# A change to a kernel

A Trainium2 kernel in raw Bass. Each change is traced through the code before it is run; then its result is given, and at the end why.

## The inputs

From the reference program:

~~~python
D_MODEL = 1024
BATCH = 1
SEQ = 512
DEPTH = 1
HEAD_DIM = 64
N_FOX_HEADS = 8
N_SB_HEADS = 8
FOX_WIDTH = N_FOX_HEADS * HEAD_DIM
SB_WIDTH = N_SB_HEADS * HEAD_DIM
MIX_WIDTH = FOX_WIDTH + SB_WIDTH
IN_COLS = 3 * FOX_WIDTH + 3 * SB_WIDTH + N_FOX_HEADS
Q_BLOCK = 128
N_MEM = 256
N_MEM_HEADS = 4
MEM_HEAD_DIM = D_MODEL // N_MEM_HEADS
D_FF = ((8 * D_MODEL // 3 + 255) // 256) * 256
CONV_WIDTH = 3
EPS = 1e-6
DEPTH_2 = 2
CHUNK = 64
N_A = DEPTH_2 // 2
N_B = DEPTH_2 - N_A
GMLP_BLOCK = 128
GATE_DIM = 2 * D_MODEL
A_GROUPS = 8
A_GROUP_DIM = GATE_DIM // A_GROUPS
B_HEADS = 8
QK_NOPE = 128
QK_ROPE = 64
V_HEAD = 128
Q_LORA = 384
KV_LORA = 256
ROPE_THETA = 10000.0
D_FF_2 = 4 * D_MODEL
_drawn_inputs = setup_inputs
def setup_inputs(seed=0):
    out = dict(first_inputs(seed))
    for name, value in second_inputs(seed + 1).items():
        if name != "x":
            out[name + "_2"] = value
    return out
def setup_inputs(seed=0):
    import zlib
    import numpy as np
    out = dict(_drawn_inputs(seed))
    spreads = {}
    factors = {'fox_out_g': 4.748,
     'sb_out_g': 4.637,
     'xattn_norm_g': 8.0,
     'mem_norm_g': 8.0,
     'ffn_norm_g': 4.35,
     'conv_b': 4.477,
     'a_ln_v_g_2': 4.817,
     'a_ln_v_b_2': 8.0,
     'b_q_norm_g_2': 8.0,
     'kv_src_norm_g_2': 4.44,
     'kv_a_norm_g_2': 3.653}
    for name, (base, spread) in spreads.items():
        noise = np.random.default_rng([zlib.crc32(name.encode()), seed]).standard_normal(out[name].shape)
        drawn = base * np.exp(spread * noise) if base else spread * noise
        out[name] = __import__('jax').numpy.asarray(drawn.astype(out[name].dtype))
    for name, factor in factors.items():
        out[name] = (out[name] * factor).astype(out[name].dtype)
    return out
~~~

## The kernel

This version passes the check below. Parts that the changes do not touch are left out, as marked.

~~~python
from contextlib import ExitStack, contextmanager
import numpy as np
import concourse.bass as bass
from concourse import mybir
F32 = mybir.dt.float32
F32R = mybir.dt.float32r
I32 = mybir.dt.int32
ALU = mybir.AluOpType
ACT = mybir.ActivationFunctionType
AX = mybir.AxisListType
P = 128
S = 512
D = 1024
KT = D // P
TT = S // P
NMEM = 256
MT = NMEM // P
# ... lines 18 to 24 left out
NOPE, ROPE, VH = 128, 64, 128
# ... lines 26 to 30 left out
COLS = 256
GRAN = 256
VECTORS = [
# ... lines 34 to 39 left out
COLUMN = {}
# ... lines 41 to 43 left out
        COLUMN[_name] = _at
        _at += _rows
NVEC = _at
# ... lines 47 to 49 left out
    def at(self, value):
        return value if self.reg is None else self.reg * self.per + value
# ... lines 52 to 61 left out
def weight_stream(w):
# ... lines 63 to 67 left out
    def rows(name, granule, stride=0):
# ... lines 69 to 89 left out
    def kv_heads(c):
        v = w["kv_w_b_2"].rearrange("(k p) n -> p k n", p=P)
        return SLOT, 8, lambda raw, i: [(raw.rearrange("p (k n) -> p k n", k=2), v[:, :, 1024 * c:1024 * c + 1024])], 0
    def mlp(up, down):
        u = lambda g, s=0: columns(up, COLS * g, stride=s)
        d = lambda g, s=0: rows(down, g, stride=s)
        return [u(0), u(1), ("loop", 7, [d(0, 4), u(2, 512), d(1, 4), u(3, 512)]), d(14), d(15)]
# ... lines 97 to 105 stand in the diff
                [columns("w_mkv", COLS * c, tiles=1) for c in range(4, 8)])
    out += [rows("w_out", c) for c in range(4)]
    out += [columns("w_mq", COLS * c) for c in range(4)] + [rows("w_mo", c) for c in range(4)]
    out += [g(0), v(0), g(1), v(1), ("loop", 4, [d(0, 4), g(2, 512), v(2, 512), d(1, 4), g(3, 512), v(3, 512)]),
            d(8), g(10), v(10), d(9), d(10)]
    out += [columns("a_w_in_2", GATE + COLS * c) for c in range(8)]
    out += [("tiles", 4)] + [columns("a_w_in_2", COLS * c) for c in range(8)]
    out += [("tiles", 2)]
    for c in range(8):
        out += [("tiles", 2)] * (c < 7) + [rows("a_w_out_2", c)]
    out += mlp("w1_0", "w2_0")
    out += [columns("b_w_q_a_2", 0), columns("b_w_q_a_2", 256, n=128, tiles=1)]
# ... lines 118 to 122 left out
def build(nc, w, out, stop=99):
    x_in, mem_in = w["x"], w["mem"]
    freq = nc.inline_tensor(np.tile((np.float32(10000.0) ** (-np.arange(0, ROPE, 2, dtype=np.float32)
                                    / np.float32(ROPE))).astype(np.float32), 4).reshape(P, 1), name="inv_freq")
    with ExitStack() as ctx:
        def sb(name, shape, dt=F32):
            return ctx.enter_context(nc.sbuf_tensor(name, shape, dt))
        def sem(name):
            return ctx.enter_context(nc.semaphore(name))
# ... lines 132 to 135 left out
        h_hi = sb("h_hi", [P, KT, S], F32R)
        h_lo = sb("h_lo", [P, KT, S], F32R)
        g_hi = sb("g_hi", [P, 4, S], F32R)
        g_lo = sb("g_lo", [P, 4, S], F32R)
        vec = sb("vec", [P, NVEC])
        ident = sb("ident", [P, P])
        ones = sb("ones", [P, P])
# ... lines 143 to 145 left out
        rstd = sb("rstd", [P, 3, S])
        rstd_col = sb("rstd_col", [P, 12])
        small = sb("small", [P, 48])
        biases = sb("biases", [P, 2, P])
        arena = sb("arena", [P, 21504])
        def at(start, *shape):
            n = int(np.prod(shape))
            v = arena[:, start:start + n]
# ... lines 154 to 164 stand in the diff
        mem_k, mem_v = at(12288, KT, NMEM), at(14336, MT, D)
        mem_q = at(0, KT, S)
# ... lines 167 to 173 stand in the diff
        bs_all, ws_t, ws_sum, ws_stage = at(16384, 8, P), at(17408, 8, P), at(18432, 8, P), at(8192, 8, P)
        lat_q, lat_kv, lat_sq = at(0, 3, S), at(1536, 2, S), at(4096, 5, S)
        mla_q, mla_k, mla_v, mla_qr = at(0, 8, S), at(4096, 8, S), at(8192, TT, 1024), at(12288, 8, S)
        rope_k, rope_t = at(18432, S), at(18944, S)
        ang, turns, pos_i = at(20480, S), at(20992, S), at(6656, S)
        rope_a, rope_b = at(20480, S), at(20992, S)
        y_final, out_stage = at(4096, KT, S), at(8192, TT, D)
# ... lines 181 to 186 stand in the diff
        tile_bank, s_bank, pt_bank, o_bank = bank[0:4], bank[4:6], bank[6], bank[7]
# ... lines 188 to 194 stand in the diff
        consts = sem("consts")
        w_loaded = [sem("w_loaded0"), sem("w_loaded1")]
        w_hi_done = sem("w_hi_done")
        w_split = sem("w_split")
        pool_gate = sem("pool_gate")
        act_gate = sem("act_gate")
        tile_full = sem("tile_full")
        tile_taken = sem("tile_taken")
        vec_t = sem("vec_t")
        hi_done = sem("hi_done")
        h_ready = sem("h_ready")
        g_ready = sem("g_ready")
        sq_done = sem("sq_done")
        acc_ready = sem("acc_ready")
        stat_full = sem("stat_full")
        std_done = sem("std_done")
        own = sem("own")
        act_own = sem("act_own")
        act_out = sem("act_out")
        t_made = sem("t_made")
        s_full = sem("s_full")
        s_masked = sem("s_masked")
        s_taken = sem("s_taken")
        p_ready = sem("p_ready")
        pt_full = sem("pt_full")
        pt_taken = sem("pt_taken")
        pv_done = sem("pv_done")
        o_taken = sem("o_taken")
        c_ready = sem("c_ready")
        gm_ready = sem("gm_ready")
        out_ready = sem("out_ready")
        stored = sem("stored")
# ... lines 227 to 230 left out
        def gain(name, i=0):
            c = COLUMN[name] + i
            return vec[:, bass.ds(c, 1)]
        UNITS = [(h, i) for h in range(8) for i in range(TT)]
        MEM_UNITS = [(h, i) for h in range(MEM_HEADS) for i in range(TT)]
        GROUP = {"fox": 2 * TT, "sb": 2 * TT, "mem": 2, "mla": TT}
        def keys(kind, i):
            return NMEM if kind == "mem" else P * (i + 1)
        stream = weight_stream(w)
        block = ctx.enter_context(nc.Block())
# ... lines 241 to 251 stand in the diff
                    sp.dma_start(dst, src).then_inc(w_loaded[slot], 16)
                chunk.n += 1
            for item in stream:
                if item[0] == "tiles":
                    continue
                if item[0] == "loop":
                    with loop(sp, item[1], [(chunk, len(item[2]))]) as i:
# ... lines 259 to 262 left out
            sp.wait_ge(out_ready, KT)
            sp.dma_start(out.rearrange("(t p) n -> p t n", p=P), out_stage).then_inc(stored, 16)
            sp.wait_ge(stored, 16)
        @block.gpsimd
        def _(pool):
            def in_turn(n, ins):
                ins.then_inc(consts, 1)
# ... lines 270 to 288 left out
            chunk, tile, loads = Count(), Count(), [Count(), Count()]
            ends = [0, 0]
            def split(item):
                size, tiles, parts, used = item
# ... lines 293 to 303 left out
                nc.gpsimd.tensor_tensor(hi, src, one, ALU.mult).then_inc(w_hi_done, 1)
                chunk.n += 1
                pool.wait_ge(w_hi_done, chunk.at(chunk.n))
# ... lines 307 to 309 left out
            for item in stream:
                if item[0] == "tiles":
                    tile.n += item[1]
                elif item[0] == "loop":
                    each, tiles, entry = len(item[2]), sum(c[1] for c in item[2]), list(ends)
# ... lines 315 to 323 left out
        def _(pe):
            chunk, tile, h_n, g_n, stats = Count(), Count(), Count(), Count(), Count()
            unit, group = Count(), Count()
            def wait_chunk():
                pe.wait_ge(w_split, chunk.at(chunk.n + 1))
# ... lines 329 to 335 left out
            def split_sum(dst, stationary, moving, arrive=None, part=None):
                n = len(stationary)
                for k in part or range(n):
                    (a_hi, a_lo), (b_hi, b_lo) = stationary[k], moving[k]
                    if arrive is not None:
                        pe.wait_ge(h_ready, arrive + k + 1)
# ... lines 342 to 370 left out
            def back(granule, tiles=range(KT), in_h=False):
                p = granule % 2
                if tiles[0] == 0:
                    wait_chunk()
                    if in_h:
                        pe.wait_ge(h_ready, h_n.n + 2)
                        h_n.n += 2
                    else:
                        pe.wait_ge(g_ready, g_n.at(g_n.n + 2))
                        g_n.n += 2
                moving = h_tiles(2, 2 * granule) if in_h else \
                    [(g_hi[:, 2 * p + k, :], g_lo[:, 2 * p + k, :]) for k in range(2)]
                for n in tiles:
                    dst = next_bank()
# ... lines 385 to 405 stand in the diff
                    full(last)
            def attention(kind, units, scores, values, n_after=lambda s: None):
                n = len(units)
                per = GROUP[kind]
                first, first_group = unit.n, group.n
                pe.wait_ge(tile_taken, tile.n)
                for s in range(n + 3):
                    if s < n:
# ... lines 414 to 417 left out
                        scores(h, i, s_bank[u % 2][:, 0:keys(kind, i)]).then_inc(s_full, 1)
# ... lines 419 to 428 left out
                    if 0 <= s - 3 < n:
# ... lines 430 to 435 left out
                        if (s - 3) % per == per - 1:
                            group.n += 1
                    n_after(s)
                unit.n += n
            def several(ops):
                for j, (dst, a, b, first, last) in enumerate(ops):
# ... lines 442 to 456 stand in the diff
                    wait_chunk()
                dst = next_bank()[:, 0:NMEM] if quarter == 0 else tile_bank[tile.n % 4][:, 0:NMEM]
                last = split_sum(dst, w_tiles(KT, slice(P * j, P * j + P)), mem_tiles(),
# ... lines 460 to 462 left out
                if s % 8 == 7:
                    chunk.n += 1
            def mem_values_of(s):
                t, half = s % 4 // 2, s % 2
# ... lines 467 to 484 left out
                                 pt[:, P * k:P * k + P], k == 0, k == i) for k in range(i + 1)])
            by_feature(arrive=h_n.n)
            h_n.n += KT
# ... lines 488 to 496 stand in the diff
            stat(sq_fox[:, 0, :])
            for c in range(3):
                by_feature()
# ... lines 500 to 529 left out
            if stop > 2:
# ... lines 531 to 536 left out
                per = [(chunk, 6), (tile, 24), (g_n, 4)]
# ... lines 538 to 540 left out
                        by_feature()
                        by_feature()
                back(8)
                by_feature()
# ... lines 545 to 555 stand in the diff
                    by_token()
                pe.wait_ge(gm_loaded, 16 * 2)
                for half in range(2):
                    b = next_bank()
                    for g in range(4):
                        last = nc.tensor.transpose(b[:, P * g:P * g + P], ws_stage[:, 4 * half + g, :], ident[:])
                    full(last)
                for half in range(2):
# ... lines 564 to 584 left out
            def mlp():
# ... lines 586 to 597 left out
            if stop > 5:
# ... lines 599 to 607 left out
                pe.wait_ge(h_ready, h_n.n + 5)
# ... lines 609 to 645 left out
            for t in range(TT):
                for half in range(2):
                    n_out = 2 * t + half
                    if t == 0:
                        pe.wait_ge(h_ready, h_n.n + 4 * half + 4)
# ... lines 651 to 660 left out
        def _(dve):
            V = nc.vector
            tile, hi_n, g_n, h_n, mine, stats, acts, made = (Count() for _ in range(8))
            sq_n, unit, group = Count(), Count(), Count()
            def keep_order(ins):
                ins.then_inc(own, 1)
                mine.n += 1
            def settle():
                dve.wait_ge(own, mine.at(mine.n))
            def take(fn):
                dve.wait_ge(tile_full, tile.at(tile.n + 1))
                b = tile_bank[tile.n % 4]
                fn(b).then_inc(tile_taken, 1)
                tile.n += 1
            def low_half(lo, hi, src, scale, ready):
                dve.wait_ge(hi_done, hi_n.at(hi_n.n + 1))
                hi_n.n += 1
                if scale is None:
                    V.tensor_tensor(lo, src, hi.bitcast(F32), ALU.subtract).then_inc(ready, 1)
# ... lines 680 to 686 stand in the diff
                g_n.n += 1
# ... lines 688 to 695 stand in the diff
                    m = n // 2
                    ins = V.tensor_tensor(s[:, 0:m, :], s[:, 0:m, :], s[:, n - m:n, :], ALU.add)
                    n -= m
                    if n > 1:
                        keep_order(ins)
                        settle()
                ins.then_inc(acc_ready, 1)
            def finish_rstd(row, col=None):
                stats.n += 1
                dve.wait_ge(std_done, stats.n)
                ins = V.reciprocal(row, row)
                if col is not None:
                    keep_order(ins)
                    ins = V.reciprocal(col, col)
                keep_order(ins)
                settle()
            def back_tile(n):
                take(lambda b: V.tensor_tensor(x[:, n, :], b[:], x[:, n, :], ALU.add))
            def back(last=None):
                for n in range(KT):
                    back_tile(n)
                    if last and n >= 1:
                        lo_h(n - 1, last)
                if last:
                    lo_h(KT - 1, last)
            def scaled(dst, by, factor=None):
                def fn(b):
                    if factor is None:
                        return V.tensor_tensor(dst, b[:], by, ALU.mult)
                    return V.scalar_tensor_tensor(dst, b[:], factor, by, ALU.mult, ALU.mult)
                return fn
            def attention(kind, units, mask, out_group, between):
                n, per = len(units), GROUP[kind]
                first = unit.n
                for s in range(n + 4):
                    if 0 <= s - 2 < n:
# ... lines 732 to 735 left out
                        if kind == "sb":
# ... lines 737 to 741 left out
                            V.tensor_tensor(prob[:, u % 2, 0:nk], prob[:, u % 2, 0:nk],
                                            stick[:, S - nk + 1:S + 1], ALU.mult).then_inc(p_ready, 1)
                        else:
                            keep_order(V.reciprocal(row_inv[:, u % 2:u % 2 + 1], row_sum[:, u % 2:u % 2 + 1]))
                            settle()
                            V.tensor_scalar(prob[:, u % 2, 0:nk], prob[:, u % 2, 0:nk],
                                            row_inv[:, u % 2:u % 2 + 1], None, ALU.mult).then_inc(p_ready, 1)
                    between(s)
                    if s < n:
# ... lines 751 to 755 left out
                        if mask is not None:
                            ins = V.tensor_tensor(b[:, nk - P:nk], b[:, nk - P:nk], mask[:], ALU.add)
# ... lines 758 to 760 left out
                        if kind != "sb":
                            ins = V.tensor_reduce(neg_max[:, u % 2:u % 2 + 1], b[:, 0:nk], AX.X, ALU.max, negate=True)
                        ins.then_inc(s_masked, 1)
                    if 0 <= s - 3 < n and (s - 3) % per == per - 1:
                        dve.wait_ge(pv_done, first + s - 3 + 1)
                        out_group((s - 3) // per, o_bank)
                        group.n += 1
                unit.n += n
            dve.wait_ge(vec_t, 1)
# ... lines 770 to 786 stand in the diff
                def two_tokens(b):
                    for t in range(MT):
                        last = V.tensor_scalar(mem_v[:, t, COLS * c:COLS * c + COLS], b[:, COLS * t:COLS * t + COLS],
                                               rstd_col[:, 4 + t:5 + t], None, ALU.mult)
                    return last
                take(two_tokens)
# ... lines 793 to 803 left out
            def head_values():
                for c in range(2):
                    for j in range(2):
                        def two_tokens(b):
                            for half in range(2):
                                t = 2 * j + half
                                last = V.tensor_scalar(fox_v[:, t, COLS * c:COLS * c + COLS],
                                                       b[:, COLS * half:COLS * half + COLS], rstd_col[:, t:t + 1],
                                                       None, ALU.mult)
                            return last
                        take(two_tokens)
            finish_rstd(rstd[:, 0, :], rstd_col[:, 0:4])
            for n in range(8):
# ... lines 817 to 829 stand in the diff
            settle()
            keep_order(V.tensor_tensor(f_a[0:8, :], f_a[0:8, :], f_z[0:8, :], ALU.subtract))
            settle()
            V.tensor_tensor_scan(neg_c[0:8, :], one_col[0:8].to_broadcast([8, S]), f_a[0:8, :], 0.0,
                                 ALU.mult, ALU.add).then_inc(c_ready, 1)
# ... lines 835 to 838 left out
            def normed(n):
                name, row, i = ("fox_out_g", 2, n) if n < 4 else ("sb_out_g", 1, n - 4)
                V.scalar_tensor_tensor(mix_o[:, n, :], mix_o[:, n, :], gain(name, i), rstd[:, row, :],
                                       ALU.mult, ALU.mult).then_inc(t_made, 1)
# ... lines 843 to 880 left out
            if stop > 1:
# ... lines 882 to 892 left out
                attention("mem", MEM_UNITS, None, mem_group,
                          lambda s: [back_tile(2 * (s - 9) % 8 + j) for j in range(2)] if 9 <= s < 20 else None)
                for n in (6, 7):
                    back_tile(n)
# ... lines 897 to 902 stand in the diff
                    for j in range(4):
                        take(lambda b: V.tensor_tensor(conv_u[:, j, 2:], b[:], rstd[:, 0, :], ALU.mult))
                def gated(granule, g_reg=0, stride=0, between=lambda: None):
                    def w_col(name, j):
                        return gain(name, g_reg * stride + 2 * granule + (j % 2) + 22 * (j // 2))
# ... lines 908 to 914 left out
                    for j in range(4):
                        dve.wait_ge(own, mine.at(mine.n - 3 + j))
                        V.scalar_tensor_tensor(conv_y[:, j, :], conv_u[:, j, 0:S], w_col("conv_w0", j),
                                               conv_y[:, j, :], ALU.mult, ALU.add).then_inc(t_made, 1)
# ... lines 919 to 921 left out
                    dve.wait_ge(t_made, made.at(made.n))
                    lows_done()
                    for j in range(2):
                        acts.n += 1
                        dve.wait_ge(act_out, acts.at(acts.n))
                        V.tensor_tensor(t_buf[:, j, :], conv_s[:, j, :], conv_y[:, 2 + j, :], ALU.mult).then_inc(t_made, 1)
                        made.n += 1
                        between()
                    dve.wait_ge(t_made, made.at(made.n))
# ... lines 931 to 939 left out
                with loop(dve, 4, [(tile, 24), (hi_n, 4), (g_n, 4), (mine, 8), (acts, 12), (made, 12)]) as i:
                    for g in range(2):
                        gated_and_back(1 + g, i, 4)
                        take_up()
# ... lines 944 to 975 stand in the diff
                V.memset(ws_t[64:128, :, 0:64], 0.0).then_inc(gm_ready, 1)
                for half in range(2):
                    take(lambda b: V.tensor_copy(ws_sum[:, 4 * half:4 * half + 4, :], b[:].rearrange("p (g n) -> p g n", n=P)))
                acts.n += 16
                dve.wait_ge(act_out, acts.n)
                for t in range(TT):
                    for c in range(4):
                        keep_order(V.bn_stats(ln_part[:, c, :], gm_v[:, t, 512 * c:512 * c + 512]))
                    settle()
                    keep_order(V.bn_aggr(ln_mv[:, t, :], ln_part[:]))
                    settle()
# ... lines 987 to 993 stand in the diff
                settle()
                for t in range(TT):
                    ins = V.tensor_scalar(gm_v[:, t, :], gm_v[:, t, :], ln_mv[:, t, 0:1], ln_std[:, t:t + 1],
# ... lines 997 to 1003 stand in the diff
                        keep_order(V.scalar_tensor_tensor(biases[:, j, :], ws_sum[:, g, :], gain("a_ln_v_b_2", c),
                                                          bs_all[:, g, :], ALU.mult, ALU.add))
                    settle()
                    for j in range(2):
                        c = 2 * g + j
                        take(lambda b: V.scalar_tensor_tensor(
                            r_buf[:, j, :].rearrange("p (t n) -> p t n", n=P), b[:].rearrange("p (t n) -> p t n", n=P),
                            gain("a_ln_v_g_2", c), biases[:, j:j + 1, :].to_broadcast([P, TT, P]), ALU.mult, ALU.add))
# ... lines 1012 to 1014 left out
                    for j in range(2):
                        dve.wait_ge(tile_taken, tile.n - 1 + j)
                        V.tensor_tensor(t_buf[:, j, :], r_buf[:, j, :], gm_u[:, 2 * g + j, :], ALU.mult).then_inc(t_made, 1)
                        made.n += 1
                    dve.wait_ge(t_made, made.n)
# ... lines 1020 to 1026 left out
            def mlp(following):
# ... lines 1028 to 1045 left out
            if stop > 5:
# ... lines 1047 to 1073 left out
                V.tensor_scalar(ang, ang, 3.1415925, -3.1415925, ALU.min, ALU.max).then_inc(t_made, 1)
# ... lines 1075 to 1097 left out
                scale = (NOPE + ROPE) ** -0.5
# ... lines 1099 to 1129 left out
            for n in range(KT):
                if stop == 99:
                    V.scalar_tensor_tensor(y_final[:, n, :], x[:, n, :], gain("final_norm_g_2", n), rstd[:, 0, :],
                                           ALU.mult, ALU.mult).then_inc(h_ready, 1)
                else:
                    V.tensor_copy(y_final[:, n, :], x[:, n, :]).then_inc(h_ready, 1)
            for t in range(TT):
                for half in range(2):
                    dve.wait_ge(tile_full, tile.n + 1)
                    b = tile_bank[tile.n % 4]
                    V.tensor_copy(out_stage[:, t, 512 * half:512 * half + 512], b[:]).then_inc(out_ready, 1)
                    tile.n += 1
        @block.scalar
        def _(act):
# ... lines 1144 to 1154 stand in the diff
            def taken(n=1):
                tile.n += n
                act.wait_ge(tile_taken, tile.at(tile.n))
            def squares(s, n, src):
                A(s[:, n, :], src, ACT.Square).then_inc(sq_done, 1)
                sq_n.n += 1
            def high_half(dst, src, scale=1.0):
# ... lines 1162 to 1168 stand in the diff
                stats.n += 1
                act.wait_ge(stat_full, stats.n)
                ins = A(row, row_src, ACT.Sqrt, scale=1.0 / width, bias=eps_t)
                if col is not None:
                    ins = A(col, col_src, ACT.Sqrt, scale=1.0 / width, bias=eps_t)
                ins.then_inc(std_done, 1)
            def back(last=False, name=None):
                if not last:
                    tile.n += KT
                    return
                for n in range(KT):
                    taken()
                    prep(n, name)
            def hi_g(granule, from_t=True):
                for j in range(2):
                    if from_t:
                        made.n += 1
                        act.wait_ge(t_made, made.at(made.n))
                    act.sem_inc(act_gate, 1)
                    high_half(g_hi[:, 2 * (granule % 2) + j, :], t_buf[:, j, :])
            def attention(kind, units, n_after=lambda s: None, n_group=lambda g: None):
                n, per = len(units), GROUP[kind]
                first = unit.n
                for s in range(n + 4):
                    if 0 <= s - 2 < n:
# ... lines 1194 to 1199 left out
                        A(prob_t[:, u % 2, 0:nk], pt_bank[:, 0:nk], ACT.Copy).then_inc(pt_taken, 1)
                    if s < n:
# ... lines 1202 to 1208 left out
                        if kind == "sb":
                            A(dst, src, ACT.Sigmoid)
                            A(keep[:, u % 2, 0:nk], src, ACT.Sigmoid, scale=-1.0).then_inc(s_taken, 1)
                        else:
                            A(dst, src, ACT.Exp, bias=neg_max[:, u % 2:u % 2 + 1],
# ... lines 1214 to 1216 left out
                    n_after(s)
                unit.n += n
            m_hi = g_hi[:].rearrange("p a b -> p (a b)").rearrange("p (k n) -> p k n", n=NMEM)
# ... lines 1220 to 1233 stand in the diff
            act.wait_ge(act_own, 1)
            A(f_a[0:8, :], f_a[0:8, :], ACT.Exp, scale=-1.0).then_inc(act_own, 1)
            act.wait_ge(act_own, 2)
# ... lines 1237 to 1242 stand in the diff
                    if first_tile:
                        act.wait_ge(h_ready, 2 * KT + g + 1)
                    squares(s, g, mix_o[:, first_tile + g, :])
                return fn
            def fox_halves(s):
                if 4 <= s < 8:
                    made.n += 1
                    act.wait_ge(t_made, made.n)
# ... lines 1251 to 1260 left out
            for n in range(4):
                made.n += 1
                act.wait_ge(t_made, made.n)
# ... lines 1264 to 1279 left out
            if stop > 2:
                root(rstd[:, 0, :], None, stat_bank[:], None, D)
                def up(granule, g_reg=0, stride=0):
                    for j in range(4):
# ... lines 1284 to 1286 left out
                        A(conv_y[:, j, :], conv_u[:, j, 2:], ACT.Identity, scale=gain("conv_w2", c),
                          bias=gain("conv_b", c)).then_inc(act_out, 1)
                        acts.n += 1
                    made.n += 4
                    for j in range(2):
                        act.wait_ge(t_made, made.at(made.n - 3 + j))
                        A(conv_s[:, j, :], conv_y[:, j, :], ACT.Silu).then_inc(act_out, 1)
# ... lines 1294 to 1297 left out
                with loop(act, 4, [(tile, 24), (hi_n, 4), (acts, 12), (made, 12)]) as i:
# ... lines 1299 to 1301 left out
                back()
                up(10)
                if stop > 3:
# ... lines 1305 to 1318 stand in the diff
                            taken()
                            act.sem_inc(act_gate, 1)
                            v = gm_v[:, 2 * j:2 * j + 2, bass.ds(i * 512 + COLS * c, COLS)]
                            A(v, v, ACT.Gelu).then_inc(act_out, 1)
                            acts.n += 1
                tile.n += 4
                for n in range(2):
                    taken()
                made.n += 1
                act.wait_ge(t_made, made.n)
                A(ln_std, ln_std, ACT.Sqrt, bias=eps_t).then_inc(act_out, 1)
                acts.n += 1
                for n in range(16):
                    if n >= 2:
                        taken()
                    A(gm_u[:, n, :], gm_u[:, n, :], ACT.Gelu).then_inc(act_out, 1)
# ... lines 1335 to 1341 left out
            def mlp(following):
                root(rstd[:, 0, :], None, stat_bank[:], None, D)
                def up(granule):
                    for j in range(2):
# ... lines 1346 to 1348 left out
                        A(g_hi[:, 2 * (granule % 2) + j, :], r_buf[:, j, :], ACT.Square).then_inc(hi_done, 1)
# ... lines 1350 to 1360 left out
            if stop > 5:
                root(rstd[:, 0, :], None, stat_bank[:], None, D)
                taken(3)
                act.dma_start(pos_i.bitcast(I32), w["positions_2"].partition_broadcast(P)).then_inc(pos_loaded, 16)
# ... lines 1365 to 1369 left out
                act.wait_ge(t_made, made.n)
                A(rope_t[:], ang, ACT.Sin).then_inc(act_out, 1)
# ... lines 1372 to 1393 left out
            if stop > 6:
                mlp(None)
            if stop != 3:
                root(rstd[:, 0, :], None, stat_bank[:], None, D)
def kernel(**inputs):
    import concourse.bacc as bacc
    from concourse.bass_utils import run_bass_kernel_spmd
    nc = bacc.Bacc("TRN2", target_bir_lowering=False, num_devices=1)
    a = {n: np.asarray(v) for n, v in inputs.items()}
# ... lines 1403 to 1421 stand in the diff
         for n, v in arrays.items()}
    out = nc.dram_tensor("out", (1, S, D), F32, kind="ExternalOutput").ap()
    build(nc, w, out[0])
    r = run_bass_kernel_spmd(nc, [arrays], core_ids=[0])
    return r.results[0]["out"]
~~~

## The check

Each version is built for the chip and then run in the instruction-level simulator with its race detector on. The run must end, and the outputs must be finite and agree with the reference within bounds. A version can fail by a data race, a semaphore race, a deadlock, NaN or inf, wrong values, a read of memory that it has not written, or a refusal by the build. The simulator fills memory that was never written with NaN and refuses most reads of bytes that still belong to an earlier tile.

## Change 1, to the kernel above

~~~diff
--- before.py
+++ after.py
@@ -97,9 +97,10 @@
     g = lambda n, s=0: columns("w_up", COLS * n, stride=s)
     v = lambda n, s=0: columns("w_up", D_FF + COLS * n, stride=s)
     d = lambda n, s=0: rows("w_down", n, stride=s)
-    out = [("tiles", 2 * KT)]
+    out = [("tiles", KT)]
     for base in (0, 3 * HEADS * HD):
         out += [columns("w_in", base + COLS * c) for c in range(4)]
+        out += [("tiles", KT)] if base == 0 else []
         out += [columns("w_in", 6 * HEADS * HD, n=HEADS, tiles=1)] if base == 0 else []
         out += [columns("w_in", base + 1024 + COLS * c) for c in range(2)]
         out += ([columns("w_mkv", COLS * c) for c in range(4)] if base == 0 else
@@ -154,11 +155,11 @@
             if len(shape) == 2:
                 return v.rearrange("p (a b) -> p a b", b=shape[1])
             return v
-        x_stage, mem_stage = at(0, TT, D), at(4096, MT, D)
+        x_stage, mem_stage = at(0, TT, D), at(14336, MT, D)
         vec_stage = at(12288, 3, P)
         mem_t = at(19456, KT, NMEM)
         sq_mem, sq_x = at(16384, KT, NMEM), at(8192, KT, S)
-        sq = at(0, KT, S)
+        sq, sq_normed = at(0, KT, S), at(4096, KT, S)
         sq_fox = at(18432, 4, S)
         fox_q, fox_k, fox_v, mix_o = at(0, 8, S), at(4096, 4, S), at(6144, TT, S), at(8192, KT, S)
         sq_sb = mix_o[:, 0:4, :]
@@ -167,7 +168,7 @@
         prob, prob_t, keep = at(16384, 2, S), at(17408, 2, S), at(18432, 2, S)
         t_buf, r_buf = at(19456, 2, S), at(20480, 2, S)
         stick = at(20480, S + 1)
-        f_z, f_a = at(20480, S), at(20992, S)
+        f_z, f_a = at(12800, S), at(13312, S)
         neg_c = rstd[:, 2, :]
         conv_u, conv_y, conv_s = at(4096, 4, S + 2), at(6656, 4, S), at(8704, 2, S)
         gm_v, gm_u = at(0, TT, GATE), at(8192, 16, S)
@@ -181,6 +182,7 @@
         neg_max, row_sum, row_inv = small[:, 0:2], small[:, 2:4], small[:, 4:6]
         eps_t, invf, phase = small[:, 6:7], small[:, 7:8], small[:, 8:9]
         one_col, b_forget = small[:, 9:10], small[:, 10:11]
+        mix0_gain = small[:, 24:32]
         ln_mv, ln_std = small[:, 12:20].rearrange("p (t s) -> p t s", s=2), small[:, 20:24]
         ln_part = biases.rearrange("p a b -> p (a b)")[:, 0:24].rearrange("p (c s) -> p c s", s=6)
         bank = [ctx.enter_context(nc.psum_tensor(f"bank{i}", [P, S], F32)) for i in range(8)]
@@ -188,7 +190,7 @@
         col_bank, stat_bank = pt_bank, o_bank
         vec_loaded = sem("vec_loaded")
         mem_loaded = sem("mem_loaded")
-        x_loaded = sem("x_loaded")
+        x_loaded = [sem(f"x_loaded{c}") for c in range(4)]
         f_loaded = sem("f_loaded")
         gm_loaded = sem("gm_loaded")
         pos_loaded = sem("pos_loaded")
@@ -241,11 +243,15 @@
         @block.sync
         def _(sp):
             chunk, loads = Count(), [Count(), Count()]
-            sp.dma_start(mem_stage, mem_in.rearrange("(t p) n -> p t n", p=P)).then_inc(mem_loaded, 16)
-            sp.dma_start(x_stage, x_in.rearrange("(t p) n -> p t n", p=P)).then_inc(x_loaded, 16)
+            x_cols = x_in.rearrange("(t p) n -> p t n", p=P)
+            for c in range(4):
+                sp.dma_start(x_stage[:, :, 256 * c:256 * c + 256], x_cols[:, :, 256 * c:256 * c + 256])\
+                  .then_inc(x_loaded[c], 16)
             def load(item, i):
                 _, _, parts, _ = item
                 slot = chunk.n % 2
+                if chunk.n == 2:
+                    sp.dma_start(mem_stage, mem_in.rearrange("(t p) n -> p t n", p=P)).then_inc(mem_loaded, 16)
                 if chunk.n >= 2:
                     sp.wait_ge(w_split, chunk.at(chunk.n - 1))
                 for dst, src in parts(raw[:, slot, :], i):
@@ -385,21 +391,23 @@
                     full(split_sum(dst[:], w_tiles(2, slice(P * n, P * n + P), rows_view), moving))
                 if tiles[-1] == KT - 1:
                     chunk.n += 1
-            def stat(acc, tokens=S, by_col=False):
+            def stat(acc, tokens=S, by_col=False, bank=stat_bank, col_at=0):
                 pe.wait_ge(acc_ready, stats.n + 1)
                 if group.n:
                     pe.wait_ge(o_taken, group.n)
                 if stats.n:
                     pe.wait_ge(std_done, stats.n)
-                last = nc.tensor.matmul(stat_bank[:, 0:tokens], ones[:], acc, start=True, stop=True)
+                if bank is not None:
+                    last = nc.tensor.matmul(bank[:, 0:tokens], ones[:], acc, start=True, stop=True)
                 for t in range(tokens // P if by_col else 0):
-                    last = nc.tensor.matmul(col_bank[:, t:t + 1], acc[:, P * t:P * t + P], ones[:, 0:1],
+                    last = nc.tensor.matmul(col_bank[:, col_at + t:col_at + t + 1], acc[:, P * t:P * t + P], ones[:, 0:1],
                                             start=True, stop=True)
                 last.then_inc(stat_full, 1)
                 stats.n += 1
             def turn(src, n_tok_tiles, tokens, loaded):
-                pe.wait_ge(loaded, 16)
                 for n in range(KT):
+                    if n % (KT // len(loaded)) == 0:
+                        pe.wait_ge(loaded[n * len(loaded) // KT], 16)
                     b = next_bank()
                     for t in range(n_tok_tiles):
                         last = nc.tensor.transpose(b[:, P * t:P * t + P], src[:, t, P * n:P * n + P], ident[:])
@@ -442,15 +450,12 @@
                     ins = nc.tensor.matmul(dst, a, b, start=first, stop=last)
                 return ins
             pe.wait_ge(consts, CONSTANTS)
-            pe.wait_ge(vec_loaded, 16 * sum(len(g) for g in VECTORS))
+            pe.wait_ge(vec_loaded, 16)
             for g, rows in enumerate(VECTORS):
                 n = sum(r for _, r in rows)
                 last = nc.tensor.transpose(s_bank[0][:, P * g:P * g + n], vec_stage[0:n, g, :], ident[0:n, 0:n])
             last.then_inc(vec_t, 1)
-            turn(mem_stage, MT, NMEM, mem_loaded)
             turn(x_stage, TT, S, x_loaded)
-            stat(sq_mem[:, 0, :], NMEM, by_col=True)
-            h_n.n += KT
             def mem_keys(s):
                 j, quarter = s % 8 // 4, s % 4
                 if s % 8 == 0:
@@ -488,9 +493,13 @@
             stat(sq_x[:, 0, :], by_col=True)
             for c in range(3):
                 by_feature()
+            turn(mem_stage, MT, NMEM, [mem_loaded])
             by_feature(1)
             by_token()
+            stat(sq_mem[:, 0, :], NMEM, by_col=True)
             by_token()
+            pe.wait_ge(h_ready, h_n.n + KT)
+            h_n.n += KT
             pe.wait_ge(c_ready, 1)
             attention("fox", UNITS, fox_scores, head_values, lambda s: mem_keys(s) if s < 32 else None)
             by_feature()
@@ -545,11 +554,11 @@
                 by_feature()
                 back(9)
                 back(10)
-                stat(sq[:, 0, :])
             if stop > 3:
                 by_token(arrive=h_n.n)
                 h_n.n += KT
                 stat(sq[:, 0, :], by_col=True)
+                stat(sq_normed[:, 0, :], by_col=True, bank=s_bank[0], col_at=TT)
                 by_token()
                 with loop(pe, 3, [(chunk, 2), (tile, 4)]):
                     by_token()
@@ -680,7 +689,8 @@
                 else:
                     V.scalar_tensor_tensor(lo, src, scale, hi.bitcast(F32), ALU.mult, ALU.subtract).then_inc(ready, 1)
             def lo_h(n, name):
-                low_half(h_lo[:, n, :], h_hi[:, n, :], x[:, n, :], gain(name, n), h_ready)
+                g = mix0_gain[:, n:n + 1] if name == "final, mix0" else gain(name, n)
+                low_half(h_lo[:, n, :], h_hi[:, n, :], x[:, n, :], g, h_ready)
             def lo_g(granule, j, src):
                 p = 2 * (granule % 2) + j
                 low_half(g_lo[:, p, :], g_hi[:, p, :], src, None, g_ready)
@@ -688,8 +698,8 @@
             def lows_done():
                 if g_n.n:
                     dve.wait_ge(g_ready, g_n.at(g_n.n))
-            def sum_squares(s, n_tiles):
-                sq_n.n += n_tiles
+            def sum_squares(s, n_tiles, made_since=None):
+                sq_n.n += n_tiles if made_since is None else made_since
                 dve.wait_ge(sq_done, sq_n.n)
                 n = n_tiles
                 while n > 1:
@@ -770,17 +780,10 @@
             keep_order(V.tensor_copy(vec[:], s_bank[0][:, 0:NVEC]))
             settle()
             for n in range(KT):
-                take(lambda b: V.tensor_copy(mem_t[:, n, :], b[:, 0:NMEM]))
-            m_hi, m_lo = (t[:].rearrange("p a b -> p (a b)").rearrange("p (k n) -> p k n", n=NMEM) for t in (g_hi, g_lo))
-            for n in range(KT):
-                low_half(m_lo[:, n, :], m_hi[:, n, :], mem_t[:, n, :], gain("mem_norm_g", n), h_ready)
-            sum_squares(sq_mem, KT)
-            for n in range(KT):
                 take(lambda b: V.tensor_copy(x[:, n, :], b[:]))
             for n in range(KT):
                 lo_h(n, "attn_norm_g")
             sum_squares(sq_x, KT)
-            finish_rstd(rstd[:, 1, 0:NMEM], rstd_col[:, 4:6])
             def mem_keys(n):
                 take(lambda b: V.tensor_tensor(mem_k[:, n, :], b[:, 0:NMEM], rstd[:, 1, 0:NMEM], ALU.mult))
             def mem_values_of(c):
@@ -817,13 +820,20 @@
                 r = slice(HD, P) if n % 2 == 0 else slice(0, HD)
                 V.memset(fox_q[r, n, :], 0.0)
             head_inputs()
+            for n in range(KT):
+                take(lambda b: V.tensor_copy(mem_t[:, n, :], b[:, 0:NMEM]))
             keep_order(V.memset(neg_c[:], 0.0))
             take(lambda b: V.tensor_tensor(f_z[0:8, :], b[0:8, :], rstd[0:8, 0, :], ALU.mult))
             dve.wait_ge(tile_taken, tile.n)
             dve.wait_ge(f_loaded, 16)
             V.tensor_scalar(f_z[0:8, :], f_z[0:8, :], b_forget[0:8], None, ALU.add).then_inc(t_made, 1)
             made.n += 1
+            m_hi, m_lo = (t[:].rearrange("p a b -> p (a b)").rearrange("p (k n) -> p k n", n=NMEM) for t in (g_hi, g_lo))
+            for n in range(KT):
+                low_half(m_lo[:, n, :], m_hi[:, n, :], mem_t[:, n, :], gain("mem_norm_g", n), h_ready)
+            sum_squares(sq_mem, KT)
             head_values()
+            finish_rstd(rstd[:, 1, 0:NMEM], rstd_col[:, 4:6])
             acts.n += 1
             dve.wait_ge(act_out, acts.n)
             keep_order(V.tensor_scalar(f_z[0:8, :], f_z[0:8, :], 0.0, None, ALU.min))
@@ -897,6 +907,8 @@
                 back("ffn_norm_g" if stop > 2 else None)
             if stop > 2:
                 V.memset(conv_u[:, :, 0:2], 0.0)
+                V.tensor_tensor(mix0_gain, vec[:, COLUMN["final_norm_g"]:COLUMN["final_norm_g"] + KT],
+                                vec[:, COLUMN["mix0"]:COLUMN["mix0"] + KT], ALU.mult)
                 sum_squares(sq, KT)
                 finish_rstd(rstd[:, 0, :])
                 def take_up():
@@ -944,32 +956,41 @@
                 gated_and_back(9)
                 take_up()
                 gated_and_back(10)
-                back()
-                sum_squares(sq, KT)
-                finish_rstd(rstd[:, 0, :])
+                back("final, mix0")
             if stop > 3:
-                for n in range(KT):
-                    V.scalar_tensor_tensor(x[:, n, :], x[:, n, :], gain("final_norm_g", n), rstd[:, 0, :],
-                                           ALU.mult, ALU.mult).then_inc(t_made, 1)
-                    made.n += 1
-                    if n:
-                        lo_h(n - 1, "mix0")
-                lo_h(KT - 1, "mix0")
-                sum_squares(sq, KT)
+                sum_squares(sq, KT, made_since=2 * KT)
+                sum_squares(sq_normed, KT, made_since=0)
                 finish_rstd(rstd[:, 0, :], rstd_col[:, 0:4])
+                dve.wait_ge(stat_full, stats.n + 1)
+                pairs = ((rstd[:, 1, :], rstd[:, 0, :], s_bank[0][:]),
+                         (rstd_col[:, 4:8], rstd_col[:, 0:4], col_bank[:, TT:2 * TT]))
+                for both, a, m in pairs:
+                    keep_order(V.tensor_tensor(both, a, m, ALU.mult))
+                settle()
+                for both, a, m in pairs:
+                    ins = V.tensor_tensor(both, both, a, ALU.mult)
+                ins.then_inc(t_made, 1)
+                made.n += 1
+                finish_rstd(rstd[:, 1, :], rstd_col[:, 4:8])
+                for both, a, m in pairs:
+                    keep_order(V.tensor_tensor(both, both, a, ALU.mult))
+                settle()
                 def gate_values(c, reg=0, stride=0):
                     for j in range(2):
                         def two_tokens(b):
                             for half in range(2):
                                 t = 2 * j + half
                                 last = V.tensor_scalar(gm_v[:, t, bass.ds(reg * stride + COLS * c, COLS)],
-                                                       b[:, COLS * half:COLS * half + COLS], rstd_col[:, t:t + 1],
+                                                       b[:, COLS * half:COLS * half + COLS], rstd_col[:, 4 + t:5 + t],
                                                        None, ALU.mult)
                             return last
                         take(two_tokens)
                 with loop(dve, 4, [(tile, 4)]) as i:
                     gate_values(0, i, 512)
                     gate_values(1, i, 512)
+                for n in range(KT):
+                    V.scalar_tensor_tensor(x[:, n, :], x[:, n, :], gain("final_norm_g", n), rstd[:, 0, :],
+                                           ALU.mult, ALU.mult)
                 for half in range(2):
                     take(lambda b: V.tensor_copy(ws_t[:, 4 * half:4 * half + 4, :], b[:].rearrange("p (g n) -> p g n", n=P)))
                 dve.wait_ge(tile_taken, tile.n)
@@ -987,7 +1008,7 @@
                 V.tensor_copy(ln_std, ln_mv[:, :, 1]).then_inc(t_made, 1)
                 made.n += 1
                 for n in range(0, 2):
-                    take(scaled(gm_u[:, n, :], rstd[:, 0, :]))
+                    take(scaled(gm_u[:, n, :], rstd[:, 1, :]))
                 acts.n += 1
                 dve.wait_ge(act_out, acts.n)
                 keep_order(V.reciprocal(ln_std, ln_std))
@@ -997,7 +1018,7 @@
                                           ALU.subtract, ALU.mult)
                 ins.then_inc(gm_ready, 1)
                 for n in range(2, 16):
-                    take(scaled(gm_u[:, n, :], rstd[:, 0, :]))
+                    take(scaled(gm_u[:, n, :], rstd[:, 1, :]))
                 def gated(g):
                     for j in range(2):
                         c = 2 * g + j
@@ -1144,11 +1165,7 @@
             A = nc.scalar.activation
             tile, hi_n, g_n, made, stats, acts, mine = (Count() for _ in range(7))
             sq_n, unit, group = Count(), Count(), Count()
-            for g, rows in enumerate(VECTORS):
-                r = 0
-                for name, n in rows:
-                    act.dma_start(vec_stage[r:r + n, g, :], w[name].rearrange("(r p) -> r p", p=P)).then_inc(vec_loaded, 16)
-                    r += n
+            act.dma_start(vec_stage, w["vectors"]).then_inc(vec_loaded, 16)
             act.dma_start(b_forget[0:8], w["b_forget"].rearrange("(p a) -> p a", a=1)).then_inc(f_loaded, 16)
             act.dma_start(invf, freq[:] if not hasattr(freq, "ap") else freq.ap()).then_inc(pos_loaded, 16)
             act.wait_ge(consts, CONSTANTS)
@@ -1162,7 +1179,10 @@
                 A(dst, src, ACT.Copy, scale=scale).then_inc(hi_done, 1)
                 hi_n.n += 1
             def prep(n, name, s=None):
-                if name:
+                if name == "final, mix0":
+                    high_half(h_hi[:, n, :], x[:, n, :], mix0_gain[:, n:n + 1])
+                    A(sq_normed[:, n, :], x[:, n, :], ACT.Square, scale=gain("final_norm_g", n)).then_inc(sq_done, 1)
+                elif name:
                     high_half(h_hi[:, n, :], x[:, n, :], gain(name, n))
                 squares(sq if s is None else s, n, x[:, n, :])
             def root(row, col, row_src, col_src, width):
@@ -1220,14 +1240,14 @@
             act.wait_ge(own, 1)
             for n in range(KT):
                 taken()
+                prep(n, "attn_norm_g", sq_x)
+            root(rstd[:, 0, :], rstd_col[:, 0:4], stat_bank[:], col_bank[:, 0:4], D)
+            tile.n += 8
+            for n in range(KT):
+                taken()
                 high_half(m_hi[:, n, :], mem_t[:, n, :], gain("mem_norm_g", n))
                 squares(sq_mem, n, mem_t[:, n, :])
-            for n in range(KT):
-                taken()
-                prep(n, "attn_norm_g", sq_x)
-            root(rstd[:, 1, 0:NMEM], rstd_col[:, 4:6], stat_bank[:, 0:NMEM], col_bank[:, 0:2], D)
-            root(rstd[:, 0, :], rstd_col[:, 0:4], stat_bank[:], col_bank[:, 0:4], D)
-            tile.n += 8 + 1
+            tile.n += 1
             made.n += 1
             act.wait_ge(t_made, made.n)
             A(f_a[0:8, :], f_z[0:8, :], ACT.Abs).then_inc(act_own, 1)
@@ -1237,6 +1257,7 @@
             A(f_a[0:8, :], f_a[0:8, :], ACT.Ln, bias=one_col[0:8]).then_inc(act_out, 1)
             acts.n += 1
             tile.n += 4
+            root(rstd[:, 1, 0:NMEM], rstd_col[:, 4:6], stat_bank[:, 0:NMEM], col_bank[:, 0:2], D)
             def squares_of_group(s, first_tile):
                 def fn(g):
                     act.wait_ge(o_taken, first_tile + g + 1)
@@ -1305,14 +1326,12 @@
                     act.dma_start(ws_stage, w["a_w_s_2"].rearrange("g i j -> i g j")).then_inc(gm_loaded, 16)
                     act.dma_start(bs_all, w["a_b_s_2"].partition_broadcast(P)).then_inc(gm_loaded, 16)
                 back()
-                back(True, None)
-                root(rstd[:, 0, :], None, stat_bank[:], None, D)
+                back(True, "final, mix0")
             if stop > 3:
-                for n in range(KT):
-                    made.n += 1
-                    act.wait_ge(t_made, made.n)
-                    prep(n, "mix0")
                 root(rstd[:, 0, :], rstd_col[:, 0:4], stat_bank[:], col_bank[:, 0:4], D)
+                made.n += 1
+                act.wait_ge(t_made, made.n)
+                root(rstd[:, 1, :], rstd_col[:, 4:8], rstd[:, 1, :], rstd_col[:, 4:8], D)
                 with loop(act, 4, [(tile, 4), (acts, 4)]) as i:
                     for c in range(2):
                         for j in range(2):
@@ -1403,19 +1422,24 @@
     arrays = {}
     def give(name, v):
         arrays[name] = np.ascontiguousarray(v)
-    for name in ("x", "mem", "attn_norm_g", "w_in", "b_forget", "fox_out_g", "sb_out_g", "w_out", "xattn_norm_g",
-                 "mem_norm_g", "w_mq", "w_mkv", "w_mo", "ffn_norm_g", "w_up", "conv_b", "w_down", "positions_2",
-                 "a_w_in_2", "a_ln_v_g_2", "a_ln_v_b_2", "a_w_s_2", "a_w_out_2", "b_w_q_a_2",
-                 "b_q_norm_g_2", "b_w_q_b_2", "b_w_o_2"):
+    for name in ("x", "mem", "w_in", "b_forget", "w_out", "w_mq", "w_mkv", "w_mo", "w_up", "w_down", "positions_2",
+                 "a_w_in_2", "a_b_s_2", "a_w_s_2", "a_w_out_2", "b_w_q_a_2", "b_w_q_b_2", "b_w_o_2"):
         give(name, a[name][0])
-    for name in ("final_norm_g", "kv_src_norm_g_2", "kv_w_a_2", "kv_a_norm_g_2", "kv_w_b_2", "final_norm_g_2"):
+    for name in ("kv_w_a_2", "kv_w_b_2"):
         give(name, a[name])
-    give("a_b_s_2", a["a_b_s_2"][0])
+    rows = dict(a)
     for i in range(3):
-        give(f"conv_w{i}", a["conv_w"][0, i])
+        rows[f"conv_w{i}"] = a["conv_w"][0, i]
     for i in range(2):
-        give(f"mix{i}", a["norm_mix_g_2"][i])
-        give(f"mlp{i}", a["norm_mlp_g_2"][i])
+        rows[f"mix{i}"], rows[f"mlp{i}"] = a["norm_mix_g_2"][i], a["norm_mlp_g_2"][i]
+    vectors = np.zeros((P, len(VECTORS), P), np.float32)
+    for g, group in enumerate(VECTORS):
+        r = 0
+        for name, n in group:
+            vectors[r:r + n, g, :] = rows[name].reshape(n, P)
+            r += n
+    give("vectors", vectors)
+    for i in range(2):
         give(f"w1_{i}", a["mlp_w1_2"][i])
         give(f"w2_{i}", a["mlp_w2_2"][i])
     w = {n: nc.dram_tensor(n, v.shape, mybir.dt.from_np(v.dtype), kind="ExternalInput").ap()
~~~

### Trace

1. Hunks in order.
   - Stream: `("tiles", 2 * KT)` becomes KT, with a second KT after four fox chunks.
   - Arena: `mem_stage` to 14336, new `sq_normed` at 4096, `f_z`/`f_a` to 12800/13312.
   - `mix0_gain = small[:, 24:32]`.
   - `x_loaded` becomes four semaphores; the x DMA is split by columns; the mem DMA is issued at chunk 2.
   - PE: `stat` gains `bank` and `col_at`; `turn` takes a list; one vec DMA (16); the mem turn and mem stat move later; the final stat goes to `sq_normed` in `s_bank[0]`.
   - DVE: mem takes, low halves and sums move; `mix0_gain` is made; the two norms are merged through `rstd[:, 1, :]` and `rstd_col[:, 4:8]`.
   - ACT: matching reorder, `prep` with "final, mix0", two roots.
   - Host: packed `vectors`.

2. Tile order. PE: 8 x turns (1-8), four `by_feature` of 2 (9-16), 8 mem turns (17-24), forget (25), `by_token` 26-27, mem stat, `by_token` 28-29. DVE: x takes 8, `head_inputs()` 8 (ACT's old `tile.n += 8 + 1` confirms 8 plus forget), mem 8, `f_z` 1, `head_values` 4. ACT: 8 taken, `tile.n += 8`, 8 taken, `+= 1`, later `+= 4`. Stream: 8, four chunks of 2 = 16, then 24, then 25. All agree.

3. Does `h_ready` now mean x first? The removed `h_n.n += KT` makes `by_feature(arrive=h_n.n)` wait for 1..8, and DVE's first eight increments are `lo_h(n, "attn_norm_g")`. The mem low halves give 9..16, covered by `pe.wait_ge(h_ready, h_n.n + KT)` with h_n 8, that is 16, before attention's `mem_keys`. The later ACT constant `2 * KT + g + 1` still starts at 16. ACT's hi order is x then mem, as is DVE's; `sq_done` is 8 then 16. The counts agree.

4. Can the opening cycle? PE's `stat(sq_mem)` waits for `acc_ready` 2 and `std_done` 1. DVE reaches `sum_squares(sq_mem)` after taking tile 25 and the mem low halves, which need ACT's mem halves, which need taken 17..24. Nothing there needs PE past tile 25. ACT runs Abs after `t_made`, Exp, Ln, then the mem root on `stat_full` 2. DVE's `finish_rstd(rstd[:, 1, 0:NMEM], ...)` follows `head_values`, needing tiles 28-29, which PE issues right after the stat. No cycle.

5. Arena at the opening. `mem_stage` is 14336..16384, beside `f_a` ending at 13824 and `sq_mem` starting at 16384; `vec_stage` ends at 12672, below `f_z`. `mem_t` 19456..21504 now lives beside `f_z`, and the move of `f_z` off 20480 separates them. `mem_k` 12288..14336 overlaps `f_z`/`f_a`: its writes are in fox attention on DVE, in takes of tiles that PE makes only after its wait for `c_ready`, which the scan that reads `f_a` posts, and ACT's last touch is waited for through `act_out`. `mem_v` overlaps `mem_stage`: its writes follow PE tiles issued after the transposes. `prob` over `sq_mem`: ACT writes it after its root has waited for `stat_full`. Closed.

6. Loads. `turn(x_stage, ...)`: n=0 waits `x_loaded[0]`, n=2 [1], n=6 `[6*4//8]` = [3]; column block c covers tiles 2c and 2c+1. Mem: n=0 only, `[mem_loaded]`. Each of these DMAs has its own semaphore, and full 16 means landed by the Trainium skill's DMA page. SP issues the mem DMA before its chunk-2 wait, so it does not depend on PE's progress. The packed vectors fill all 128 rows, in the same group order, and come in one DMA, so 16 is the correct count. Names in `rows` cover conv, mix and mlp; the others come from `a` and reshape to (n, 128).

7. `mix0_gain`: written by DVE before `sum_squares(sq, KT)`, whose following `finish_rstd` settles on `own`. First DVE reader is `lo_h` much later; ACT reads after `taken()` of granule 10's back tiles, which DVE increments later in its FIFO. Columns 24:32 touch no printed slice (0:11, 12:24). Closed.

8. `sq_normed` 4096..8192 covers `conv_u` (4096..6152) and part of `conv_y` (6656..8704). Could ACT overwrite a conv value still read? ACT writes after `taken()` for `back(10)`; DVE takes those tiles only after `gated_and_back(10)` finished its reads of both buffers. ACT's own conv uses are waited for through `act_out` by DVE before it takes those tiles. `ws_stage` begins at 8192, outside. `h_hi` is overwritten then too, but PE's last `by_feature` precedes `back(10)`, whose `tile_full` gates the take.

9. Squares: ACT posts two `sq_done` per n, 16 total; `made_since=2 * KT` then 0. ACT's own `sq_n` advances only 8; no use of it on ACT is shown in the printed lines.

10. Two stats. First: stat_bank and `col_bank[:, 0:4]`. Second waits `std_done` for the first, so ACT has read both before `col_bank[:, 4:8]` and `s_bank[0]` are written. Does `start=True` spoil columns already made? The Trainium skill's PSUM page says it clears bits, not data. `s_bank[0]`'s memory-attention readers finished long before on ACT and DVE. DVE waits `stat_full, stats.n + 1`, the second stat; each tensor_tensor has at most one PSUM input. PE then writes only tile banks, so no bank is shared with the DVE read.

11. Values: `both` = a·m, then a²·m; root gives sqrt(a²m/D + eps); the reciprocal times a is the product of both norms. Since m sums (x·final_g)², this equals normalising the normed x. h carries x·final_g·mix0. `rstd_col[:, 4 + t]` for t 0..3 stays in 4:8. Residual x is scaled by `rstd[:, 0, :]` after the gate loop, once ACT's reads are behind `std_done`, and before any back tile adds to it.

12. Handshake: DVE posts one `t_made` on the second pair's last op; ACT adds one to `made` and waits. The first pair's op completed earlier in that FIFO. ACT's second root is in place and posts `std_done`, which `finish_rstd` awaits, followed by settles. Stat, root and finish counts are two each, as before. `gm_v` 0..8192 overwrites `sq` and `sq_normed` after that `finish_rstd`, hence after `stat_full` 2.

13. Weighing: the riskiest new access is `sq_normed` over conv buffers and under `gm_v`, closed by `taken()` on one side and `std_done` on the other. Second is `f_z` under `mem_k`, closed by PE's wait for `c_ready` ahead of the tiles that DVE takes, and by `act_out`. No fault was found; the forecast is a pass, with residual doubt in unprinted lines.

Verdict before the run: it passes the check (chance of passing: 80 in 100).

### Result

The version passed the check.

## Why change 1 passed

A near version deadlocked:

~~~text
DeadlockException: Deadlock detected!
simulate(): machine quiescent with 12 timeline(s) still parked — deadlock:
  Core 0: DVE waits for ACT, ACT waits for DVE.
  The program has branches, so an instruction said to be still to come may never run.
  Core 0: DVE is stuck at I-8362 (Reciprocal, kernel.py:716): std_done (Sem125) is 1 and must be >= 2. ACT I-11485 (Activation, kernel.py:1191) would add 1, but comes 129 instructions after I-11289, where ACT is stuck; 11 more instructions would add to it.
[cut]
~~~

From that version to this one:

~~~diff
--- before.py
+++ after.py
@@ -1258,4 +1258,5 @@
             acts.n += 1
             tile.n += 4
+            root(rstd[:, 1, 0:NMEM], rstd_col[:, 4:6], stat_bank[:, 0:NMEM], col_bank[:, 0:2], D)
             def squares_of_group(s, first_tile):
                 def fn(g):
~~~

The change moves the memory norm behind most of the fox projections, and with it one handshake that is spread over three engines. PE posts `stat(sq_mem[:, 0, :], NMEM, by_col=True)` after tile 27. ACT must answer with a `root`, which posts `std_done`. DVE waits for that in `finish_rstd(rstd[:, 1, 0:NMEM], rstd_col[:, 4:6])`.

The first `root` (x) brings `std_done` to 1. The memory `root`, placed after `tile.n += 4`, brings it to 2. It needs `stat_full` 2, which PE can post: PE's stat needs only the memory sums and `std_done` 1, and DVE makes those sums before `head_values()`. ACT's `act_out` for the forget gate also precedes the root, so no cycle forms.

The near version lacks exactly that `root`. Its message shows DVE at a `Reciprocal` with `std_done` 1, needing 2. The next ACT instruction that would add comes 129 instructions after I-11289, where ACT itself waits for DVE. ACT's wait is likely inside the fox attention; the message does not name it.

The deciding rule, from the code, is that each `stat` and `finish_rstd` pair needs its own `root` on ACT, ahead of any ACT wait on DVE work that follows that `finish_rstd`. The message confirms it. The chip was not run.

The trace in hindsight. The forecast was right. Step 4 decided it: it placed ACT's memory root after Ln, on `stat_full` 2, before DVE's `finish_rstd`, and found no cycle. The near run shows that this root is what the order depends on, though step 13 does not list it among the risks. Step 3 has one wrong number: with `g` 0 the wait `2 * KT + g + 1` starts at 17, one above the 16 increments of the two opening norms, so its conclusion that the counts agree still holds. Step 9 left ACT's `sq_n` open because no use of it is printed; the pass settles that doubt for the simulator. Step 10's claim about the earlier `s_bank[0]` readers rests partly on left-out attention lines, and the pass reports no race there.

To carry over. When a norm's statistic is moved to another point in the program, check that its matmul, its `root` on ACT and its `finish_rstd` on DVE all moved. The `root` must come before any ACT wait on DVE work that follows that `finish_rstd`.
